# Forward pass of a hybrid state-space, attention and feed-forward network

A Trainium2 kernel in raw Bass, and a series of changes to it. Each change is traced through the code, then its result is given.

The kernel first records every instruction as a lambda in one of five `Queue` objects (PE, V, A, G, SP), and the engine blocks later run them through `play`. Each `do` or `many` returns a pair of semaphore and count, and a later instruction that is given this pair waits for it; a DMA has its own semaphore, counted in steps of 16. Weights stream through two `raw` buffers and are split into high and low parts, and `mm3` multiplies them in three passes into PSUM banks drawn in turn from `dense`. `Slot` and `Ring` hand out banks and temporaries together with the pairs that release them. The residual stays in `X`, and its eight planes are stored to `out` as the last gate finishes them.

## The inputs

The reference program's inputs, by name, type and shape:

~~~text
x: float32 [1, 512, 1024]
c: float32 [1, 1024]
ada_w: float32 [2, 1024, 3072]
ada_b: float32 [2, 3072]
norm_g: float32 [2, 1024]
m_in_w: float32 [1, 1024, 5152]
m_conv_w: float32 [1, 4, 3072]
m_conv_b: float32 [1, 3072]
m_dt_bias: float32 [1, 32]
m_a_log: float32 [1, 32]
m_d: float32 [1, 32]
m_norm_g: float32 [1, 2048]
m_out_w: float32 [1, 2048, 1024]
kv_ada_w: float32 [1024, 2048]
kv_ada_b: float32 [2048]
kv_norm_g: float32 [1024]
kv_w: float32 [1024, 2048]
sb_in_w: float32 [1, 1024, 2048]
sb_out_w: float32 [1, 1024, 1024]
final_g: float32 [1024]
p_2: float32 [1, 1, 512, 256]
norm_mix_g_2: float32 [1, 1024]
w_in_2: float32 [1, 1024, 5632]
hgrn_lb_logits_2: float32 [1, 512]
hgrn_onorm_g_2: float32 [1, 128]
attn_qnorm_g_2: float32 [1, 64]
attn_knorm_g_2: float32 [1, 64]
attn_rel_bias_2: float32 [1, 8, 257]
w_branch_a_2: float32 [1, 512, 1024]
w_branch_b_2: float32 [1, 512, 1024]
w_out_2: float32 [1, 1024, 1024]
norm_ffn_g_2: float32 [1, 1024]
w_ffn_gate_2: float32 [1, 1024, 2816]
w_ffn_up_2: float32 [1, 1024, 2816]
w_ffn_down_2: float32 [1, 2816, 1024]
norm_ple_g_2: float32 [1, 1024]
w_ple_gate_2: float32 [1, 1024, 1024]
w_ple_proj_2: float32 [1, 256, 1024]
~~~

## The kernel

This version passes the check below. Parts that the changes do not touch are left out, as marked.

~~~python
from contextlib import ExitStack
import numpy as np
import concourse.bass as bass
from concourse import mybir
F32 = mybir.dt.float32
F32R = mybir.dt.float32r
U8 = mybir.dt.uint8
ALU = mybir.AluOpType
ACT = mybir.ActivationFunctionType
AX = mybir.AxisListType.X
S = 512
D = 1024
EPS = 1e-6
DFF = 2816
NB = D // 128
def _cols(name, c0, n, k0=0, kb=8):
    return (name, k0, kb, ((c0, n),))
def weight_plan():
    plan = []
    ada = lambda i, c: ("ada_w", i, 8, ((c, 256),))
    for c in range(0, 2048, 256):
        plan.append(("ada", ada(0, c)))
    plan.append(("dt", ("m_in_w", 0, 8, ((5120, 32), (0, 96)))))
    for g in range(4):
        plan.append(("bc", ("m_in_w", 0, 8, ((4096 + 128 * g, 128), (4608 + 128 * g, 128)))))
        for i in range(2):
            plan.append(("xs", _cols("m_in_w", 2048 + 512 * g + 256 * i, 256)))
        for i in range(2):
            plan.append(("z", _cols("m_in_w", 512 * g + 256 * i, 256)))
        if g < 4:
            plan.append(("ada", ada(0, 2048 + 256 * g)))
    for half in range(2):
        for i in range(4):
            plan.append(("out", _cols("m_out_w", 256 * i, 256, 8 * half)))
            if half == 0:
                plan.append(("ada", ("kv_ada_w", 0, 8, ((512 * i, 256),))))
                plan.append(("ada", ("kv_ada_w", 0, 8, ((512 * i + 256, 256),))))
    for i in range(8):
        plan.append(("kv", _cols("kv_w", 256 * i, 256)))
        plan.append(("ada", ada(1, 256 * i)))
    for i in range(4):
        plan.append(("q", _cols("sb_in_w", 256 * i, 256)))
        plan.append(("ada", ada(1, 2048 + 256 * i)))
    for i in range(4):
        plan.append(("sz", _cols("sb_in_w", 1024 + 256 * i, 256)))
    for i in range(4):
        plan.append(("so", _cols("sb_out_w", 256 * i, 256)))
    for i in range(18):
        plan.append(("in2", _cols("w_in_2", 256 * i, 256)))
    for i in range(2):
        plan.append(("wa", _cols("w_branch_a_2", 512 * i, 512, 0, 4)))
    for i in range(2):
        plan.append(("in2", _cols("w_in_2", 4608 + 512 * i, 256)))
        plan.append(("in2", _cols("w_in_2", 4864 + 512 * i, 256)))
        plan.append(("wb", _cols("w_branch_b_2", 512 * i, 512, 0, 4)))
    for i in range(4):
        plan.append(("wo2", _cols("w_out_2", 256 * i, 256)))
    for i in range(11):
        plan.append(("fg", _cols("w_ffn_gate_2", 256 * i, 256)))
        plan.append(("fu", _cols("w_ffn_up_2", 256 * i, 256)))
    for i in range(4):
        for k0, kb in ((0, 8), (8, 8), (16, 6)):
            plan.append(("fd", _cols("w_ffn_down_2", 256 * i, 256, k0, kb)))
    plan.append(("pp", _cols("w_ple_proj_2", 0, 1024, 0, 2)))
    for i in range(4):
        plan.append(("pg", _cols("w_ple_gate_2", 256 * i, 256)))
    return plan
def chunk_words(spec):
    return spec[2] * sum(n for _, n in spec[3])
VEC = [("c", 8), ("ada_b", 48), ("norm_g", 16), ("conv_w", 96), ("conv_b", 24), ("m_d", 16),
       ("m_norm_g", 16), ("kv_ada_b", 16), ("kv_norm_g", 8), ("final_g", 8), ("mix_g", 8),
       ("lb", 4), ("onorm", 1), ("qn", 1), ("kn", 1), ("ffn_g", 8), ("ple_g", 8), ("dtb", 1), ("alog", 1)]
CON = [("ident", 128), ("ones", 128), ("bones", 128), ("cmask", 128), ("smask", 512), ("amask", 128)]
def offsets(table):
    out, at = {}, 0
    for name, n in table:
        out[name] = (at, n)
        at += n
    return out, at
VOFF, VLEN = offsets(VEC)
COFF, CLEN = offsets(CON)
class Queue:
    def __init__(self, name, sem):
        self.name, self.sem, self.n, self.items, self.seen = name, sem, 0, [], {}
    def wait(self, *after):
        for t in after:
            if t is None:
                continue
            if isinstance(t, list):
                self.wait(*t)
                continue
            sem, value = t
            if self.seen.get(id(sem), 0) < value:
                self.seen[id(sem)] = value
                self.items.append((None, sem, value))
    def do(self, fn, *after):
        self.wait(*after)
        self.n += 1
        self.items.append((fn, self.sem, 1))
        return (self.sem, self.n)
    def many(self, fns, *after):
        self.wait(*after)
        for fn in fns[:-1]:
            self.items.append((fn, None, 0))
        self.n += 1
        self.items.append((fns[-1], self.sem, 1))
        return (self.sem, self.n)
    def last(self):
        return (self.sem, self.n) if self.n else None
    def dma(self, fn, sem, count, *after):
        self.wait(*after)
        self.items.append((fn, sem, 16))
        return (sem, 16 * count)
    def play(self, eng):
        for fn, sem, value in self.items:
            if fn is None:
                eng.wait_ge(sem, value)
            else:
                i = fn(eng)
                if sem is not None:
                    i.then_inc(sem, value)
class Slot:
    def __init__(self, ap):
        self.ap, self.rel = ap, []
    def take(self):
        r, self.rel = self.rel, []
        return r
class Ring:
    def __init__(self, slots):
        self.slots, self.i = slots, -1
    def next(self):
        self.i += 1
        return self.slots[self.i % len(self.slots)]
def program(nc, wstream, vec, con, masks, xT, pT, rbx, out, scratch):
    ctx = ExitStack()
    with ctx:
        sbt = lambda n, shape, dt=F32, c=ctx: c.enter_context(nc.sbuf_tensor(n, shape, dt))
        sem = lambda n: ctx.enter_context(nc.semaphore(n))
        PE, V, A, G, SP = (Queue(n, sem("s_" + n)) for n in ("pe", "dve", "act", "pool", "sp"))
        RAW = 2
# ... lines 141 to 143 left out
        X = sbt("X", [128, NB, S])
        HH = sbt("HH", [128, NB, S], F32R)
        HL = sbt("HL", [128, NB, S], F32R)
        cv = sbt("cv", [128, VLEN])
        cc = sbt("cc", [128, CLEN])
        mk = sbt("mk", [128, 7, 128], U8)
        ada = sbt("ada", [128, 64])
        G1 = sbt("G1", [128, 32])
        cact = sbt("cact", [128, 8])
        accs = [Slot(sbt(f"acc{i}", [128, 256])) for i in range(2)]
        R = sbt("R", [128, S])
        tmpr = Ring([Slot(sbt(f"tmp{i}", [128, S])) for i in range(3)])
        banks = [ctx.enter_context(nc.psum_tensor(f"bank{i}", [128, S], F32)) for i in range(8)]
        dense = Ring([Slot(b) for b in banks[:3]])
        aux = [Slot(b) for b in banks[3:]]
        vcol = lambda name: cv[:, VOFF[name][0]:VOFF[name][0] + VOFF[name][1]]
        ccol = lambda name: cc[:, COFF[name][0]:COFF[name][0] + COFF[name][1]]
        ident, ones, bones = ccol("ident"), ccol("ones"), ccol("bones")
        cmask, smask, amask = ccol("cmask"), ccol("smask"), ccol("amask")
        ld = []
        m0, m1 = tmpr.slots[0], tmpr.slots[1]
        for n, (dst, src) in enumerate(((cv[:, :], vec), (cc[:, :], con), (m0.ap[:, :], masks[:, 0:512]),
                                        (m1.ap[:, 0:384], masks[:, 512:896]))):
            ld.append(A.dma(lambda e, d=dst, s=src: e.dma_start(d, s), sem(f"s_ld{n}"), 1))
        t_x = A.dma(lambda e: e.dma_start(X[:, :, :], xT), sem("s_ldx"), 1)
        t_vec, t_con = ld[0:2]
        m0.rel = [V.do(lambda e: e.tensor_copy(mk[:, 0:4, :], m0.ap[:, :].rearrange("p (a b) -> p a b", a=4)), ld[2])]
        m1.rel = [V.do(lambda e: e.tensor_copy(mk[:, 4:7, :], m1.ap[:, 0:384].rearrange("p (a b) -> p a b", a=3)), ld[3])]
        t_mk = m1.rel[0]
        plan = weight_plan()
        starts, at = [], 0
        for _, spec in plan:
            starts.append(at)
            at += 128 * chunk_words(spec)
        s_raw = [sem(f"s_raw{i}") for i in range(RAW)]
        raw_rel = [[] for _ in range(RAW)]
        w_rel = [[], []]
        st = {"dma": 0, "split": 0, "use": 0, "pair": 0}
        loaded, split = {}, {}
        def emit_dma(upto):
            while st["dma"] <= min(upto, len(plan) - 1):
                i = st["dma"]
                n = chunk_words(plan[i][1])
                r = i % RAW
                src = wstream[starts[i]:starts[i] + 128 * n].rearrange("(p n) -> p n", p=128)
                loaded[i] = SP.dma(lambda e, r=r, n=n, src=src: e.dma_start(raw[:, r, 0:n], src),
                                   s_raw[r], i // RAW + 1, raw_rel[r])
                raw_rel[r] = []
                st["dma"] += 1
# ... lines 193 to 210 left out
        def use(kind):
            i = st["use"]
            assert plan[i][0] == kind, (plan[i], kind)
            st["use"] += 1
            emit_split(i)
            emit_split(i + 1)
            emit_dma(i + 1)
            return i
        def ada_chunk(col, bias, bank):
            i = use("ada")
            r = i % RAW
# ... lines 222 to 237 left out
        def next_bias(i):
            if i < 12:
                return 2 * i, cv[:, VOFF["ada_b"][0] + 2 * i:VOFF["ada_b"][0] + 2 * i + 2]
            if i < 20:
                o = VOFF["kv_ada_b"][0] + 2 * (i - 12)
                return 2 * i, cv[:, o:o + 2]
            o = VOFF["ada_b"][0] + 24 + 2 * (i - 20)
            return 2 * i, cv[:, o:o + 2]
        ada_at = [0]
        def ada_step():
            col, bias = next_bias(ada_at[0])
            ada_at[0] += 1
            return ada_chunk(col, bias, dense.next())
        def mm3(i, kb0, n0, n1, ncols, h, bank_ap, t0, t1, kfirst, klast, token_major):
            b = split[i][0]
# ... lines 253 to 255 left out
            wl = wlo[:, b, 0:kb * ncols].rearrange("p (k n) -> p k n", k=kb)
            fns = []
            for k in range(kb):
                for m, (w, x) in enumerate(((wh, hh), (wh, hl), (wl, hh))):
                    wa, xa = w[:, k, n0:n1], x[:, kb0 + k, t0:t1]
                    l, r = (xa, wa) if token_major else (wa, xa)
                    fns.append(lambda e, l=l, r=r, o=bank_ap, s=(kfirst and k == 0 and m == 0),
                               z=(klast and k == kb - 1 and m == 2): e.matmul(o, l, r, start=s, stop=z))
            return fns
        def block(i, j, ncols, h, ht, bank, first=True, last=True, kb0=0):
            fns = mm3(i, kb0, 128 * j, 128 * j + 128, ncols, h, bank.ap[:, :], 0, S, first, last, False)
            t = PE.many(fns, split[i][1], split[i][2], ht, bank.take() if first else None)
            w_rel[split[i][0]] = [t]
            return t
        def block_tok(i, tb, ncols, h, ht, bank, half, first):
            fns = mm3(i, 0, 0, ncols, ncols, h, bank.ap[:, 256 * half:256 * half + ncols],
                      128 * tb, 128 * tb + 128, True, True, True)
            t = PE.many(fns, split[i][1], split[i][2], ht, bank.take() if first else None)
            w_rel[split[i][0]] = [t]
            return t
        def sumsq(src, n, bank, after, onesm=None, pre=None):
            onesm = ones if onesm is None else onesm
            t = None
            for k in range(n):
                q = tmpr.next()
                sk = src(k)
                ts = A.do(lambda e, q=q, sk=sk: e.activation(q.ap[:, :], sk, ACT.Square), after[k], q.take())
                t = PE.do(lambda e, q=q, k=k, onesm=onesm: e.matmul(bank.ap[:, :], onesm, q.ap[:, :], start=(k == 0),
                                                       stop=(k == n - 1)),
                          ts, t_con, bank.take() if k == 0 else None)
                q.rel = [t]
            return t
        def rsqrt(bank, count, dst, after, free):
            t = A.do(lambda e: e.activation(dst, bank.ap[:, :], ACT.Ln, scale=1.0 / count, bias=eps_ap), after,
                     t_eps, free)
            bank.rel = [t]
            return A.do(lambda e: e.activation(dst, dst, ACT.Exp, scale=-0.5), t)
        lnexp = lambda: A.items.append((lambda e: e.preload_act_table_set("natural_log_exp_and_others"), None, 0))
        exptanh = lambda: A.items.append((lambda e: e.preload_act_table_set("exp_and_others"), None, 0))
        def modulated(gains, shift, hfree, xt, rt):
            out_t = []
            for k in range(NB):
                q = tmpr.next()
                t = V.do(lambda e, q=q, k=k: e.scalar_tensor_tensor(
                    q.ap[:, :], X[:, k, :], gains[:, k:k + 1], R[:, :], ALU.mult, ALU.mult), xt, rt, q.take())
# ... lines 301 to 304 left out
                else:
                    th = A.do(lambda e, q=q, k=k: e.activation(
                        HH[:, k, :], q.ap[:, :], ACT.Identity, bias=shift[:, k:k + 1]), t, hfree)
                    tl = V.do(lambda e, q=q, k=k: e.scalar_tensor_tensor(
                        HL[:, k, :], q.ap[:, :], shift[:, k:k + 1], HH[:, k, :].bitcast(F32),
                        ALU.add, ALU.subtract), t, th, hfree)
                q.rel = [th, tl]
                out_t.append([th, tl])
            return out_t
        def fence(*queues):
            marks = [q.last() for q in (PE, V, A, G)]
            for q in queues or (V, A, G):
                q.wait(*[m for m in marks if m])
            return marks
        def gain(dst, g, scale, t):
            return V.do(lambda e: e.scalar_tensor_tensor(dst, scale, 1.0, g, ALU.add, ALU.mult), t, t_vec)
        eps = sbt("eps", [128, 1])
        eps_ap = eps[:, 0:1]
        t_eps = V.do(lambda e: e.memset(eps[:, :], EPS))
        sg = sbt("sg", [128, 8])
        t = A.do(lambda e: e.activation(sg[:, :], vcol("c"), ACT.Sigmoid), t_vec)
        t_c = V.do(lambda e: e.tensor_tensor(cact[:, :], sg[:, :], vcol("c"), ALU.mult), t, t_vec)
        lnexp()
        for _ in range(8):
            t_ada = ada_step()
        tg = gain(G1[:, 0:8], cv[:, VOFF["norm_g"][0]:VOFF["norm_g"][0] + 8], ada[:, 8:16], t_ada)
        t = sumsq(lambda k: X[:, k, :], NB, aux[0], [t_x] * NB)
        rt = rsqrt(aux[0], D, R[:, :], t, None)
# ... lines 333 to 336 left out
        Y = psb("Y", [128, 16, S])
        XS = [psb(f"XS{i}", [128, 4, S]) for i in range(2)]
        BC = [psb(f"BC{i}", [128, 2, S]) for i in range(2)]
        AC = psb("AC", [128, 8, S])
        E = psb("E", [128, 8, 128])
        EA = psb("EA", [128, 4, 128])
        XD = [psb(f"XD{i}", [128, 8, 64]) for i in range(2)]
        XW = psb("XW", [128, 8, 64])
        BT = psb("BT", [128, 128])
        CB = psb("CB", [128, 128])
        YT = psb("YT", [128, 4, 128])
        ST = psb("ST", [128, 8, 64])
        U = [Slot(psb(f"U{i}", [128, S + 3])) for i in range(2)]
        cbh = psb("cbh", [128, 24])
        WE = psb("WE", [128, 4, 8])
        EL = psb("EL", [128, 4, 8])
        dtk = psb("dtk", [128, 4, 32])
        atk = psb("atk", [128, 4, 32])
        i = use("dt")
        bank = dense.next()
        fns = mm3(i, 0, 0, 128, 128, (HH, HL), bank.ap[:, :], 0, S, True, True, False)
        t = PE.many(fns, split[i][1], split[i][2], ht[:], bank.take())
        w_rel[split[i][0]] = [t]
        xb, dd, ac = (YT[0:32, :, :].rearrange("p a b -> p (a b)"), EA[0:32, :, :].rearrange("p a b -> p (a b)"),
                      E[0:32, 0:4, :].rearrange("p a b -> p (a b)"))
        dtb, alog = cv[0:32, VOFF["dtb"][0]:VOFF["dtb"][0] + 1], cv[0:32, VOFF["alog"][0]:VOFF["alog"][0] + 1]
        tb_ = V.do(lambda e, bank=bank: e.tensor_scalar(xb, bank.ap[0:32, :], dtb, None, ALU.add), t)
        bank.rel = [tb_]
        t = A.do(lambda e: e.activation(dd, xb, ACT.Abs), tb_)
        t = A.do(lambda e: e.activation(dd, dd, ACT.Exp, scale=-1.0), t)
        t = A.do(lambda e: e.activation(dd, dd, ACT.Ln, bias=1.0), t)
        t_dt = V.do(lambda e: e.scalar_tensor_tensor(dd, xb, 0.0, dd, ALU.max, ALU.add), t)
        aneg = cbh[0:32, 0:1]
        t = A.do(lambda e: e.activation(sg[0:32, 0:1], alog, ACT.Exp), t_c)
        t = V.do(lambda e: e.tensor_scalar(xb, dd, sg[0:32, 0:1], -1.0, ALU.mult, ALU.mult), t, t_dt)
        for c in range(4):
            t_ac = V.do(lambda e, c=c: e.tensor_tensor_scan(
                ac[:, 128 * c:128 * c + 128], smask[0:32, 0:128], xb[:, 128 * c:128 * c + 128], 0.0,
                ALU.mult, ALU.add), t, t_con)
        s_sc = sem("s_sc")
        t_sc = SP.dma(lambda e: e.dma_start(scratch, ac), s_sc, 1, t_ac)
        bank = dense.next()
        fns = []
        for n, src in ((0, dd), (1, ac)):
            for c in range(4):
                o = 128 * n + 32 * c
                fns.append(lambda e, o=o, src=src, c=c, b=bank: e.transpose(
                    b.ap[:, o:o + 32], src[:, 128 * c:128 * c + 128], ident[0:32, 0:32]))
        t = PE.many(fns, t_ac, t_dt, t_con, bank.take())
        t1 = V.do(lambda e, b=bank: e.tensor_copy(dtk[:, :, :], b.ap[:, 0:128].rearrange("p (c h) -> p c h", c=4)), t)
        t_tk = V.do(lambda e, b=bank: e.tensor_copy(atk[:, :, :], b.ap[:, 128:256].rearrange("p (c h) -> p c h", c=4)), t)
        bank.rel = [t1, t_tk]
        for u in U:
            t_u = V.do(lambda e, u=u: e.memset(u.ap[:, 0:3], 0.0))
            u.rel = [t_u]
        t_cbh = V.do(lambda e: e.tensor_scalar(cbh[:, :], vcol("conv_b"), 0.5, None, ALU.mult), t_vec)
        exptanh()
        def conv_silu(bank, t, blk, dst, free):
            u = next_u()
            tu = A.do(lambda e: e.activation(u.ap[:, 3:S + 3], bank.ap[:, :], ACT.Copy, scale=0.5), t, u.take())
            bank.rel = [tu]
            q = tmpr.next()
            w = lambda j: cv[:, VOFF["conv_w"][0] + 24 * j + blk:VOFF["conv_w"][0] + 24 * j + blk + 1]
            t = V.do(lambda e: e.tensor_scalar(q.ap[:, :], u.ap[:, 3:S + 3], w(3), cbh[:, blk:blk + 1],
                                               ALU.mult, ALU.add), tu, t_cbh, q.take())
# ... lines 402 to 412 left out
        next_u = uring.next
        def twice_silu(bank, t, dst, free):
            h = tmpr.next()
            ta = A.do(lambda e: e.activation(h.ap[:, :], bank.ap[:, :], ACT.Tanh, scale=0.5), t, h.take())
            t = V.do(lambda e: e.scalar_tensor_tensor(dst, h.ap[:, :], 1.0, bank.ap[:, :], ALU.add, ALU.mult), ta, free)
            bank.rel = [t]
            h.rel = [t]
            return t
        def twice_silu_into(q, bank, t):
            ta = A.do(lambda e: e.activation(q.ap[:, :], bank.ap[:, :], ACT.Tanh, scale=0.5), t, q.take())
            t = V.do(lambda e: e.scalar_tensor_tensor(q.ap[:, :], q.ap[:, :], 1.0, bank.ap[:, :], ALU.add, ALU.mult), ta)
            bank.rel = [t]
            return t
        H = (HH, HL)
# ... lines 427 to 463 left out
        def ssd(g):
# ... lines 465 to 518 left out
            def finish(c, r):
# ... lines 520 to 523 left out
                for h in range(8):
                    q, o = h // 2, 64 * (h % 2)
                    fns.append(lambda e, h=h, q=q, o=o: e.matmul(
                        bd.ap[o:o + 64, 128 * q:128 * q + 128], xd[:, h, :], E[:, h, :], start=True, stop=True))
                td = PE.many(fns, r["m"], r["xd"], bd.take())
                prev["e"] = td
                prev[("xd", c % 2)] = td
# ... lines 531 to 535 left out
                if c < 3:
# ... lines 537 to 542 left out
                    else:
                        t = V.do(lambda e: e.tensor_tensor(
                            ST[:, :, :], ST[:, :, :], EL[:, c, :].unsqueeze(2).to_broadcast([128, 8, 64]), ALU.mult),
                            to, tel)
                        t = V.do(lambda e: e.tensor_tensor(ST[:, :, :], ST[:, :, :], bsv, ALU.add), t, ts)
                    bs.rel = [t]
                    prev["st"] = t
                else:
                    prev["sto"] = to
                bdv = bd.ap[:, :].rearrange("p (q t) -> p q t", q=4)
                if c > 0:
                    bov = bo.ap[:, :].rearrange("p (q t) -> p q t", q=4)
                    t = V.do(lambda e: e.tensor_tensor(YT[:, :, :], bov, EA[:, :, :], ALU.mult), to, r["ea"])
                    bo.rel = [t]
                    prev["ea"] = t
                    t = V.do(lambda e: e.tensor_tensor(YT[:, :, :], bdv, YT[:, :, :], ALU.add), t, td)
                    bd.rel = [t]
                    yv = YT
                else:
                    t, yv = td, bdv
                for q in range(4):
                    tt = V.do(lambda e, q=q, yv=yv: e.scalar_tensor_tensor(
                        xs[:, q, cs], xs[:, q, cs], cv[:, VOFF["m_d"][0] + 4 * g + q:VOFF["m_d"][0] + 4 * g + q + 1],
                        yv[:, q, :], ALU.mult, ALU.add), t)
                if c == 0:
                    bd.rel = [tt]
                return tt
            r = prep(0)
            yield
            for c in range(4):
                tt = finish(c, r)
                if c < 3:
                    r = prep(c + 1)
                yield
# ... lines 577 to 579 left out
            for q in range(4):
                done.append(V.do(lambda e, q=q: e.scalar_tensor_tensor(
                    Y[:, 4 * g + q, :], xs[:, q, :], 0.5, Y[:, 4 * g + q, :], ALU.mult, ALU.mult), tt, y_t[g][q]))
            xs_rel[p] = [done[-1]]
            ssd_done[g] = done
            yield
        def interleave(*gens):
            live = [list(g) for g in gens]
            while live:
                for g in list(live):
                    for _ in range(g[1]):
                        try:
                            next(g[0])
                        except StopIteration:
                            live.remove(g)
                            break
# ... lines 596 to 599 left out
        def group_norm(g, hfree):
# ... lines 601 to 612 left out
            return marks
        def split_act(src, hi, lo, t, free, eng=None):
            th = A.do(lambda e: e.activation(hi, src, ACT.Copy), t, free)
            tl = (eng or V).do(lambda e: e.tensor_tensor(lo, src, hi.bitcast(F32), ALU.subtract), t, th, free)
            return [th, tl]
        xt = [t_x] * NB
        def residual(bank, t, k, gcol):
            if gcol is None:
                r = V.do(lambda e: e.tensor_tensor(X[:, k, :], bank.ap[:, :], X[:, k, :], ALU.add), t, xt[k])
            else:
                r = V.do(lambda e: e.scalar_tensor_tensor(X[:, k, :], bank.ap[:, :], ada[:, gcol + k:gcol + k + 1],
                                                          X[:, k, :], ALU.mult, ALU.add), t, xt[k])
            bank.rel = [r]
            xt[k] = r
            return r
        hfree = PE.last()
        marks0 = group_norm(0, hfree) + group_norm(1, hfree)
        def out_proj(half, hts):
            for i4 in range(4):
                i = use("out")
                for j in range(2):
                    bank = dense.next()
                    t = block(i, j, 256, H, hts, bank)
                    residual(bank, t, 2 * i4 + j, 16)
                    yield
                if half == 0:
                    ada_step()
                    ada_step()
                    yield
# ... lines 642 to 650 left out
        KT = psb("KT", [128, NB, S])
        VT = psb("VT", [128, 4, D])
        QT = psb("QT", [128, NB, S])
        OZ = psb("OZ", [128, NB, S])
# ... lines 655 to 803 left out
        OA = psb("OA", [128, 2, 4, S], F32R)
        QB = psb("QB", [128, 4, S])
        KB = psb("KB", [128, 4, S])
        VB = psb("VB", [128, 4, 512])
        ph2 = ExitStack()
        psb2 = lambda n, shape, dt=F32: sbt(n, shape, dt, ph2)
        HQ = psb2("HQ", [128, 4, S])
        HK = psb2("HK", [128, 4, S])
        HT = [psb2("HT0", [128, 4 * S]), psb2("HT1", [128, 2 * S])]
        HI = psb2("HI", [128, 4, 512])
        GG = psb2("GG", [128, 4, S])
        AD = psb2("AD", [128, 4, 4, 128])
# ... lines 816 to 990 left out
        OFF = [psb2("OFF", [128, 4, 128])] + [
# ... lines 992 to 1000 left out
        BW = Ring([Slot(psb2(f"BW{i}", [128, S])) for i in range(2)])
        PS = Ring([Slot(psb2(f"PS{i}", [128, S])) for i in range(3)])
        PT = Ring([Slot(psb2(f"PT{i}", [128, 4, 128])) for i in range(2)])
        OB = psb2("OB", [128, 2, 4, S], F32R)
        SGA = psb2("SGA", [128, 8, S])
        SGB = psb2("SGB", [128, 4, S])
        sm = Ring([Slot(psb2(f"sm{i}", [128, 4])) for i in range(4)])
        for src, marks, gname in ((QB, qbt, "qn"), (KB, kbt, "kn")):
            for n in range(4):
                b = aux[n % 2]
                t = sumsq(lambda k: src[:, n, :], 1, b, [marks[n]], onesm=bones)
                r = tmpr.next()
                rt = rsqrt(b, 64, r.ap[:, :], t, r.take())
                marks[n] = V.do(lambda e, n=n, r=r, src=src, gname=gname: e.scalar_tensor_tensor(
                    src[:, n, :], src[:, n, :], vcol(gname), r.ap[:, :], ALU.mult, ALU.mult), rt, t)
                r.rel = [marks[n]]
        s_bw = [sem("s_bw0"), sem("s_bw1")]
        bw = {}
        def load_bias(h):
            b = BW.next()
            t = SP.dma(lambda e: e.dma_start(b.ap[:, :], rbx[h]), s_bw[h % 2], h // 2 + 1, b.take(), t_fence)
            t = G.do(lambda e: e.memset(b.ap[0:64, 448:512], -1e30), t)
            bw[h] = (b, t)
        t_fence = [q.last() for q in (V, A, G, PE)]
        def band_unit(h, tb):
# ... lines 1026 to 1031 left out
            a, m = PS.next(), sm.next()
            av = a.ap[:, 0:hi]
            if tb == 0:
                if h == 0:
                    load_bias(0)
                if h + 1 < 8:
                    load_bias(h + 1)
            b, tb_ = bw[h]
            t = V.do(lambda e: e.scalar_tensor_tensor(av, z, 0.125, b.ap[:, S - hi:S], ALU.mult, ALU.add),
                     tz, tb_, a.take())
            bz.rel = [t]
            if tb == 3:
                b.rel = [t]
            t = V.do(lambda e, m=m: e.tensor_reduce(m.ap[:, 0:1], av, AX, ALU.max), t, m.take())
            t = V.do(lambda e, m=m: e.tensor_scalar(m.ap[:, 1:2], m.ap[:, 0:1], -1.0, None, ALU.mult), t)
            t = A.do(lambda e, m=m: e.activation(av, av, ACT.Exp, bias=m.ap[:, 1:2], accum_out=m.ap[:, 2:3]), t)
            yield
            t = V.do(lambda e, m=m: e.reciprocal(m.ap[:, 3:4], m.ap[:, 2:3]), t)
            t = V.do(lambda e, m=m: e.tensor_scalar(av, av, m.ap[:, 3:4], None, ALU.mult), t)
            m.rel = [t]
            bt = tbanks.next()
            tt = PE.many([lambda e, s=s: e.transpose(bt.ap[:, 128 * s:128 * s + 128], av[:, 128 * s:128 * s + 128], ident)
                          for s in range(tb + 1)], t, bt.take())
            a.rel = [tt]
            at = PT.next()
            tc = A.do(lambda e: e.activation(at.ap[:, 0:tb + 1, :], bt.ap[:, 0:hi].rearrange("p (s t) -> p s t", t=128),
                                             ACT.Copy), tt, at.take())
            bt.rel = [tc]
            yield
            ob = aux[4]
            free = ob.take() if (o == 0 and tb == 0) else None
# ... lines 1063 to 1066 left out
            if o == 64 and tb == 3:
                q = tmpr.next()
                t = A.do(lambda e: e.activation(q.ap[:, :], ob.ap[:, :], ACT.Copy), tp, q.take())
                ob.rel = [t]
# ... lines 1071 to 1073 left out
        obt = []
        sga = {}
        def gate(i, j, dst, free):
            bank = dense.next()
            t = block(i, j, 256, H, ht[:], bank)
            t = A.do(lambda e: e.activation(dst, bank.ap[:, :], ACT.Tanh, scale=0.5), t, free)
            bank.rel = [t]
            return t
        def gates_a():
            for i4 in range(4):
                i = use("in2")
                for j in range(2):
                    n = 2 * i4 + j
                    sga[n] = gate(i, j, SGA[:, n, :], None)
                    yield
        exptanh()
        interleave((pipelined([band_unit(h, tb) for h in range(8) for tb in range(4)], 3), 4), (gates_a(), 1))
        for i2 in range(2):
            i = use("wa")
            for j in range(4):
                n = 4 * i2 + j
                bank = dense.next()
                t = block(i, j, 512, (OA[:, 0, :, :], OA[:, 1, :, :]), oat, bank)
                sga[n] = V.do(lambda e, n=n, bank=bank: e.scalar_tensor_tensor(
                    SGA[:, n, :], SGA[:, n, :], 1.0, bank.ap[:, :], ALU.add, ALU.mult), t, sga[n])
                bank.rel = [sga[n]]
        sgb_free = [None] * 4
        for i2 in range(2):
            tg = []
            for c in range(2):
                i = use("in2")
                for j in range(2):
                    tg.append(gate(i, j, SGB[:, 2 * c + j, :], sgb_free[2 * c + j]))
            i = use("wb")
            for j in range(4):
                n = 4 * i2 + j
                bank = dense.next()
                t = block(i, j, 512, (OB[:, 0, :, :], OB[:, 1, :, :]), obt, bank)
                t = V.do(lambda e, j=j, bank=bank: e.scalar_tensor_tensor(
                    SGB[:, j, :], SGB[:, j, :], 1.0, bank.ap[:, :], ALU.add, ALU.mult), t, tg[j])
                bank.rel = [t]
                sga[n] = V.do(lambda e, n=n, j=j: e.tensor_tensor(SGA[:, n, :], SGB[:, j, :], SGA[:, n, :], ALU.add), t, sga[n])
                sgb_free[j] = sga[n]
        hfree = PE.last()
        marks = []
        for n in range(NB):
            t = V.do(lambda e, n=n: e.tensor_scalar(SGA[:, n, :], SGA[:, n, :], 0.5, None, ALU.mult), sga[n])
            marks.append(split_act(SGA[:, n, :], HH[:, n, :], HL[:, n, :], t, hfree))
        for i4 in range(4):
            i = use("wo2")
            for j in range(2):
                bank = dense.next()
                t = block(i, j, 256, H, marks, bank)
                residual(bank, t, 2 * i4 + j, None)
        lnexp()
        t = sumsq(lambda k: X[:, k, :], NB, aux[0], xt)
        rt = rsqrt(aux[0], D, R[:, :], t, V.last())
        ht = modulated(vcol("ffn_g"), None, PE.last(), xt, rt)
        exptanh()
# ... lines 1133 to 1136 left out
        FH = psb("FH", [128, 22, S], F32R)
        FL = psb("FL", [128, 22, S], F32R)
        ft = []
        for i11 in range(11):
            ig = use("fg")
            bg = []
            for j in range(2):
                bank = dense.next()
                t = block(ig, j, 256, H, ht[:], bank)
                q = tmpr.next()
                bg.append((q, twice_silu_into(q, bank, t)))
            iu = use("fu")
# ... lines 1149 to 1174 left out
        PF = psb("PF", [128, 2, S])
        PR = psb("PR", [128, 2, 2, S], F32R)
        PP = psb("PP", [128, 8, S])
# ... lines 1178 to 1188 left out
        for i4 in range(4):
            i = use("pg")
            for j in range(2):
                n = 2 * i4 + j
                bank = dense.next()
                t = block(i, j, 256, H, ht[:], bank)
                q = tmpr.next()
                ta = A.do(lambda e, q=q, bank=bank: e.activation(q.ap[:, :], bank.ap[:, :], ACT.Sigmoid), t, q.take())
                bank.rel = [ta]
                t = V.do(lambda e, q=q, n=n: e.tensor_tensor(q.ap[:, :], q.ap[:, :], PP[:, n, :], ALU.mult), ta, ppt[n])
                t = V.do(lambda e, q=q, n=n: e.tensor_tensor(X[:, n, :], X[:, n, :], q.ap[:, :], ALU.add), t, xt[n])
                q.rel = [t]
                SP.dma(lambda e, n=n: e.dma_start(out[128 * n:128 * n + 128, :], X[:, n, :]), s_out, n + 1, t)
# ... lines 1202 to 1206 left out
        def _(e):
            SP.play(e)
        @blk.tensor
        def _(e):
            PE.play(e)
        @blk.vector
        def _(e):
            V.play(e)
        @blk.scalar
        def _(e):
            A.play(e)
        @blk.gpsimd
        def _(e):
            G.play(e)
def columns(v):
    v = v.reshape(-1, 128)
    return v.T
def constants():
    i = np.arange(128)
    s, t = i[:, None], i[None, :]
    ident = (s == t).astype(np.float32)
    bones = ((s // 64) == (t // 64)).astype(np.float32)
    cmask = (s <= t).astype(np.float32)
    smask = (np.arange(512)[None, :] - 384 < s - 1).astype(np.float32)
    amask = (t < s).astype(np.float32)
    con = np.concatenate([ident, np.ones((128, 128), np.float32), bones, cmask, smask, amask], axis=1)
    masks = np.stack([((s // (2 * m)) == (t // (2 * m))) & ((s // m) % 2 == 0) & ((t // m) % 2 == 1)
                      for m in (1, 2, 4, 8, 16, 32, 64)], axis=1).astype(np.float32).reshape(128, 896)
    return np.ascontiguousarray(con), np.ascontiguousarray(masks)
def kernel(**inputs):
    import concourse.bacc as _bacc
    from concourse.bass_utils import run_bass_kernel_spmd as _run
    a = {k: np.asarray(v) for k, v in inputs.items()}
    parts = []
    for _, (name, k0, kb, cols) in weight_plan():
        w = a[name]
        if name == "ada_w":
            w, k0 = w[k0], 0
        elif w.ndim == 3:
            w = w[0]
        w = w[128 * k0:128 * (k0 + kb)]
        w = np.concatenate([w[:, c:c + n] for c, n in cols], axis=1)
        parts.append(w.reshape(kb, 128, -1).transpose(1, 0, 2).reshape(-1))
    wstream = np.concatenate(parts)
    first = np.zeros((2, 128), np.float32)
    first[0, 0:32] = a["m_dt_bias"][0]
    first[1, 0:32] = a["m_a_log"][0]
    vec = np.concatenate([
        columns(a["c"]), columns(a["ada_b"]), columns(a["norm_g"]), columns(a["m_conv_w"]),
        columns(a["m_conv_b"]), columns(np.repeat(a["m_d"][0], 64)), columns(a["m_norm_g"]),
        columns(a["kv_ada_b"]), columns(a["kv_norm_g"]), columns(a["final_g"]), columns(a["norm_mix_g_2"]),
        columns(a["hgrn_lb_logits_2"]), columns(a["hgrn_onorm_g_2"]),
        columns(np.tile(a["attn_qnorm_g_2"][0], 2)), columns(np.tile(a["attn_knorm_g_2"][0], 2)),
        columns(a["norm_ffn_g_2"]), columns(a["norm_ple_g_2"]), first.T], axis=1)
    con, masks = constants()
    xT = a["x"][0].T.reshape(8, 128, 512).transpose(1, 0, 2)
    pT = a["p_2"][0, 0].T.reshape(2, 128, 512).transpose(1, 0, 2)
    q, j = np.arange(128)[:, None], np.arange(512)[None, :]
    rbx = a["attn_rel_bias_2"][0][:, np.clip(q - j + 384, -128, 128) + 128]
    arrays = {"wstream": wstream, "vec": vec, "con": con, "masks": masks, "xT": xT, "pT": pT, "rbx": rbx}
    arrays = {k: np.ascontiguousarray(v) for k, v in arrays.items()}
    nc = _bacc.Bacc("TRN2", target_bir_lowering=False, num_devices=1)
    aps = {k: nc.dram_tensor(k, v.shape, mybir.dt.from_np(v.dtype), kind="ExternalInput").ap()
           for k, v in arrays.items()}
    out = nc.dram_tensor("out", (1024, 512), F32, kind="ExternalOutput").ap()
    scratch = nc.dram_tensor("scratch", (32, 512), F32, kind="Internal").ap()
    program(nc, out=out, scratch=scratch, **aps)
    r = _run(nc, [arrays], core_ids=[0])
    return np.ascontiguousarray(r.results[0]["out"].T).reshape(1, 512, 1024)
~~~

## The check

Each version is built for the chip and then run in the instruction-level simulator with its race detector on. The run must end, and the outputs must be finite and agree with the reference within bounds. A version can fail by a data race (a PSUM bank conflict among them), a semaphore race, a deadlock, NaN or inf, wrong values, a read of memory that it has not written, or a refusal by the build. The simulator fills memory that was never written with NaN and refuses most reads of bytes that still belong to an earlier tile.

## Change 1, to the kernel above

~~~diff
--- before.py
+++ after.py
@@ -1,3 +1,4 @@
+import types
 from contextlib import ExitStack
 import numpy as np
 import concourse.bass as bass
@@ -79,6 +80,9 @@
     return out, at
 VOFF, VLEN = offsets(VEC)
 COFF, CLEN = offsets(CON)
+def bound(fn):
+    cells = tuple(types.CellType(c.cell_contents) for c in fn.__closure__ or ())
+    return types.FunctionType(fn.__code__, fn.__globals__, fn.__name__, fn.__defaults__, cells)
 class Queue:
     def __init__(self, name, sem):
         self.name, self.sem, self.n, self.items, self.seen = name, sem, 0, [], {}
@@ -96,20 +100,20 @@
     def do(self, fn, *after):
         self.wait(*after)
         self.n += 1
-        self.items.append((fn, self.sem, 1))
+        self.items.append((bound(fn), self.sem, 1))
         return (self.sem, self.n)
     def many(self, fns, *after):
         self.wait(*after)
         for fn in fns[:-1]:
-            self.items.append((fn, None, 0))
+            self.items.append((bound(fn), None, 0))
         self.n += 1
-        self.items.append((fns[-1], self.sem, 1))
+        self.items.append((bound(fns[-1]), self.sem, 1))
         return (self.sem, self.n)
     def last(self):
         return (self.sem, self.n) if self.n else None
     def dma(self, fn, sem, count, *after):
         self.wait(*after)
-        self.items.append((fn, sem, 16))
+        self.items.append((bound(fn), sem, 16))
         return (sem, 16 * count)
     def play(self, eng):
         for fn, sem, value in self.items:
@@ -360,7 +364,7 @@
         xb, dd, ac = (YT[0:32, :, :].rearrange("p a b -> p (a b)"), EA[0:32, :, :].rearrange("p a b -> p (a b)"),
                       E[0:32, 0:4, :].rearrange("p a b -> p (a b)"))
         dtb, alog = cv[0:32, VOFF["dtb"][0]:VOFF["dtb"][0] + 1], cv[0:32, VOFF["alog"][0]:VOFF["alog"][0] + 1]
-        tb_ = V.do(lambda e, bank=bank: e.tensor_scalar(xb, bank.ap[0:32, :], dtb, None, ALU.add), t)
+        tb_ = V.do(lambda e: e.tensor_scalar(xb, bank.ap[0:32, :], dtb, None, ALU.add), t)
         bank.rel = [tb_]
         t = A.do(lambda e: e.activation(dd, xb, ACT.Abs), tb_)
         t = A.do(lambda e: e.activation(dd, dd, ACT.Exp, scale=-1.0), t)
@@ -561,7 +565,7 @@
                 else:
                     t, yv = td, bdv
                 for q in range(4):
-                    tt = V.do(lambda e, q=q, yv=yv: e.scalar_tensor_tensor(
+                    tt = V.do(lambda e, q=q: e.scalar_tensor_tensor(
                         xs[:, q, cs], xs[:, q, cs], cv[:, VOFF["m_d"][0] + 4 * g + q:VOFF["m_d"][0] + 4 * g + q + 1],
                         yv[:, q, :], ALU.mult, ALU.add), t)
                 if c == 0:
@@ -1042,12 +1046,12 @@
             bz.rel = [t]
             if tb == 3:
                 b.rel = [t]
-            t = V.do(lambda e, m=m: e.tensor_reduce(m.ap[:, 0:1], av, AX, ALU.max), t, m.take())
-            t = V.do(lambda e, m=m: e.tensor_scalar(m.ap[:, 1:2], m.ap[:, 0:1], -1.0, None, ALU.mult), t)
-            t = A.do(lambda e, m=m: e.activation(av, av, ACT.Exp, bias=m.ap[:, 1:2], accum_out=m.ap[:, 2:3]), t)
+            t = V.do(lambda e: e.tensor_reduce(m.ap[:, 0:1], av, AX, ALU.max), t, m.take())
+            t = V.do(lambda e: e.tensor_scalar(m.ap[:, 1:2], m.ap[:, 0:1], -1.0, None, ALU.mult), t)
+            t = A.do(lambda e: e.activation(av, av, ACT.Exp, bias=m.ap[:, 1:2], accum_out=m.ap[:, 2:3]), t)
             yield
-            t = V.do(lambda e, m=m: e.reciprocal(m.ap[:, 3:4], m.ap[:, 2:3]), t)
-            t = V.do(lambda e, m=m: e.tensor_scalar(av, av, m.ap[:, 3:4], None, ALU.mult), t)
+            t = V.do(lambda e: e.reciprocal(m.ap[:, 3:4], m.ap[:, 2:3]), t)
+            t = V.do(lambda e: e.tensor_scalar(av, av, m.ap[:, 3:4], None, ALU.mult), t)
             m.rel = [t]
             bt = tbanks.next()
             tt = PE.many([lambda e, s=s: e.transpose(bt.ap[:, 128 * s:128 * s + 128], av[:, 128 * s:128 * s + 128], ident)
@@ -1094,7 +1098,7 @@
                 n = 4 * i2 + j
                 bank = dense.next()
                 t = block(i, j, 512, (OA[:, 0, :, :], OA[:, 1, :, :]), oat, bank)
-                sga[n] = V.do(lambda e, n=n, bank=bank: e.scalar_tensor_tensor(
+                sga[n] = V.do(lambda e: e.scalar_tensor_tensor(
                     SGA[:, n, :], SGA[:, n, :], 1.0, bank.ap[:, :], ALU.add, ALU.mult), t, sga[n])
                 bank.rel = [sga[n]]
         sgb_free = [None] * 4
@@ -1109,15 +1113,15 @@
                 n = 4 * i2 + j
                 bank = dense.next()
                 t = block(i, j, 512, (OB[:, 0, :, :], OB[:, 1, :, :]), obt, bank)
-                t = V.do(lambda e, j=j, bank=bank: e.scalar_tensor_tensor(
+                t = V.do(lambda e: e.scalar_tensor_tensor(
                     SGB[:, j, :], SGB[:, j, :], 1.0, bank.ap[:, :], ALU.add, ALU.mult), t, tg[j])
                 bank.rel = [t]
-                sga[n] = V.do(lambda e, n=n, j=j: e.tensor_tensor(SGA[:, n, :], SGB[:, j, :], SGA[:, n, :], ALU.add), t, sga[n])
+                sga[n] = V.do(lambda e: e.tensor_tensor(SGA[:, n, :], SGB[:, j, :], SGA[:, n, :], ALU.add), t, sga[n])
                 sgb_free[j] = sga[n]
         hfree = PE.last()
         marks = []
         for n in range(NB):
-            t = V.do(lambda e, n=n: e.tensor_scalar(SGA[:, n, :], SGA[:, n, :], 0.5, None, ALU.mult), sga[n])
+            t = V.do(lambda e: e.tensor_scalar(SGA[:, n, :], SGA[:, n, :], 0.5, None, ALU.mult), sga[n])
             marks.append(split_act(SGA[:, n, :], HH[:, n, :], HL[:, n, :], t, hfree))
         for i4 in range(4):
             i = use("wo2")
~~~

Queue.do, many and dma now store each lambda through bound, which copies its closure cells when it is queued, and several lambdas lose the default arguments that fixed bank, yv, m, n or j. Two things are to be checked: whether every closure variable of a queued lambda already holds its intended value when bound copies it, and whether each lambda without defaults reaches bound before its loop moves on.

`bound` fills each new cell from `c.cell_contents` and keeps `fn.__defaults__`, so a lambda plays with what its names held inside `do`, `many` or `dma`. The tiles themselves are not copied, only the references. `rsqrt` names `eps_ap`, which is assigned far below its `def`, but the first call, `rt = rsqrt(aux[0], D, R[:, :], t, None)`, stands below `eps_ap = eps[:, 0:1]`, so the cell is filled. The names in `split_act`, `residual` and `sumsq` are parameters, locals or tiles of `program`, all set before the queueing call.

The lambda behind `tb_` is queued after the "dt" draw of `bank` and before the draw for the transposes. `yv` is set by the branch directly above its loop, and `q` stays a default. `a, m = PS.next(), sm.next()` sets `m` in each generator frame before the lambdas that name it are queued. In the "wa", "wb" and halving loops `V.do` is called in the loop body, so each pass copies its own `n`, `j` and `bank` before the loop advances: eight halvings take `n` from 0 to 7. Every waited pair still belongs to the buffer that its lambda names.

Verdict: it passes the check.

Result: the version passed the check.

## Change 2, to the kernel above

~~~diff
--- before.py
+++ after.py
@@ -1094,7 +1094,7 @@
                 n = 4 * i2 + j
                 bank = dense.next()
                 t = block(i, j, 512, (OA[:, 0, :, :], OA[:, 1, :, :]), oat, bank)
-                sga[n] = V.do(lambda e, n=n, bank=bank: e.scalar_tensor_tensor(
+                sga[n] = V.do(lambda e: e.scalar_tensor_tensor(
                     SGA[:, n, :], SGA[:, n, :], 1.0, bank.ap[:, :], ALU.add, ALU.mult), t, sga[n])
                 bank.rel = [sga[n]]
         sgb_free = [None] * 4
~~~

The V lambda that combines SGA[:, n, :] with the "wa" product now takes n and bank from the enclosing scope instead of from default arguments. Two things are to be checked: whether n and bank, when V.play calls the lambda, still have the values of the iteration that queued it, and whether the bank it reads is the one that the wait on t and bank.rel protect.

`Queue.do` stores the bare lambda, and `V.play` calls it after `program` has recorded everything. `n` and `bank` are locals of `program`; the last printed loop, over "pg", leaves `n = 2 * i4 + j` at 7 and `bank` at its last draw. All eight "wa" combinations therefore read and write `SGA[:, 7, :]`, in place of planes 0 to 7.

Take j = 0 and j = 1. The second reads the plane that the first has just written. It waits for `t`, its PE block, and for `sga[1]`, still the gate's A count. That PE block waits for `split[i]` and `oat`, fixed before the j loop, and for the next of the three `dense` banks in the ring, not the one that j = 0 releases. No wait carries the first combination's V count.

The Trainium skill's page "VectorE: DVE Perf Modes" says that consecutive Vector instructions do not make a read-after-write safe without a semaphore. `bank` is a second fault: one bank serves all eight reads while the waits follow three. The unordered access to plane 7 stands at the second combination, whichever bank that is.

Verdict: it fails with a data race.

Result: the version failed with a data race.

~~~text
RaceCondition: Single-core race (core 0)
READ(SGA) without proper synchronization with prior op WRITE(SGA) which is DVE instruction #1425, but this READ is only synchronized with DVE instructions through #1423.
Prior Instruction I-11411 : DVE TensorScalarPtr wait:S[s_pe]>=645 out=[dt.float32@SGA_set+3584:[[4096, 128], [1, 512]]] in=[dt.float32@SGA_set+3584:[[4096, 128], [1, 512]], 1, dt.float32@bank1_set:[[512, 128], [1, 512]]] op0=AluOpType.add reverse0=False op1=AluOpType.mult reverse1=False apply_transpose=False is_tensor_scalar_addr=False is_scalar_tensor_tensor=True is_tensor_tensor_scan=False negate_second_output=False  update:S[s_dve]++1
[cut]
~~~

## Change 3, to the kernel above

~~~diff
--- before.py
+++ after.py
@@ -1117,7 +1117,7 @@
         hfree = PE.last()
         marks = []
         for n in range(NB):
-            t = V.do(lambda e, n=n: e.tensor_scalar(SGA[:, n, :], SGA[:, n, :], 0.5, None, ALU.mult), sga[n])
+            t = V.do(lambda e: e.tensor_scalar(SGA[:, n, :], SGA[:, n, :], 0.5, None, ALU.mult), sga[n])
             marks.append(split_act(SGA[:, n, :], HH[:, n, :], HL[:, n, :], t, hfree))
         for i4 in range(4):
             i = use("wo2")
@@ -1227,7 +1227,8 @@
     ident = (s == t).astype(np.float32)
     bones = ((s // 64) == (t // 64)).astype(np.float32)
     cmask = (s <= t).astype(np.float32)
-    smask = (np.arange(512)[None, :] - 384 < s - 1).astype(np.float32)
+    smask = np.ones((128, 512), np.float32)
+    smask[:, 384:] = (t < s - 1)
     amask = (t < s).astype(np.float32)
     con = np.concatenate([ident, np.ones((128, 128), np.float32), bones, cmask, smask, amask], axis=1)
     masks = np.stack([((s // (2 * m)) == (t // (2 * m))) & ((s // m) % 2 == 0) & ((t // m) % 2 == 1)
~~~

The lambda that halves SGA[:, n, :] takes n from the enclosing scope instead of a default argument, and smask is built from ones with its last 128 columns overwritten. Two things are to be checked: whether each of the eight halvings addresses its own n when V.play calls it, and whether smask equals the former array at every element, on both sides of column 384.

The halving lambda is stored bare, and `n` is a local of `program` that the "pg" loop leaves at 7 before any `play`. So all eight halvings read and write `SGA[:, 7, :]`, while their waits remain `sga[0]` to `sga[7]`.

The last V instruction queued before them is the sum for i2 = 1, j = 3, which writes `SGA[:, 7, :]`. It waits for `t`, the combination just ahead of it, so V's `seen` count stops one short of the sum itself. The first halving passes `sga[0]`, a much lower V count, and `Queue.wait` appends nothing. It reads plane 7 directly behind the instruction that writes it, with no semaphore between. The Trainium skill's page "VectorE: DVE Perf Modes" states that program order on this engine does not make such a read safe.

In `smask`, columns from 384 on agree: both test `t < s - 1`. At column 383 the former test is -1 < s - 1, false in row 0, where the new array holds 1. That second fault alters only values, which are compared after the run; the unordered read is met during it.

Verdict: it fails with a data race.

Result: the version failed with a data race.

~~~text
RaceCondition: Single-core race (core 0)
READ(SGA) without proper synchronization with prior op WRITE(SGA) which is DVE instruction #1448, but this READ is only synchronized with DVE instructions through #1447.
Prior Instruction I-11465 : DVE TensorTensor wait:S[s_dve]>=1447 out=[dt.float32@SGA_set+3584:[[4096, 128], [1, 512]]] in=[dt.float32@SGB_set+1536:[[2048, 128], [1, 512]], dt.float32@SGA_set+3584:[[4096, 128], [1, 512]]] op=AluOpType.add  update:S[s_dve]++1
[cut]
~~~

## Change 4, on top of change 1

~~~diff
--- before.py
+++ after.py
@@ -113,7 +113,7 @@
         return (self.sem, self.n) if self.n else None
     def dma(self, fn, sem, count, *after):
         self.wait(*after)
-        self.items.append((bound(fn), sem, 16))
+        self.items.append((fn, sem, 16))
         return (sem, 16 * count)
     def play(self, eng):
         for fn, sem, value in self.items:
@@ -284,7 +284,7 @@
                 q = tmpr.next()
                 sk = src(k)
                 ts = A.do(lambda e, q=q, sk=sk: e.activation(q.ap[:, :], sk, ACT.Square), after[k], q.take())
-                t = PE.do(lambda e, q=q, k=k, onesm=onesm: e.matmul(bank.ap[:, :], onesm, q.ap[:, :], start=(k == 0),
+                t = PE.do(lambda e, q=q, k=k: e.matmul(bank.ap[:, :], onesm, q.ap[:, :], start=(k == 0),
                                                        stop=(k == n - 1)),
                           ts, t_con, bank.take() if k == 0 else None)
                 q.rel = [t]
~~~

Queue.dma stores its lambda without bound again, and the matmul lambda in sumsq takes onesm from its closure instead of a default argument. Two things are to be checked: whether every variable a DMA lambda leaves to its closure, such as b and h in load_bias, is unchanged between queueing and play, and whether the onesm that bound copies is the matrix meant for that sumsq call.

`load_bias` sets `b = BW.next()` as a local and takes `h` as a parameter. Each call makes fresh cells, and nothing in the call assigns either name after `SP.dma`, so at `play` the lambda still names its own slot and `rbx[h]`. The constant loads fix `d` and `s` as defaults, `emit_dma` fixes `r`, `n` and `src`, and the store to `out` fixes `n`. What those and the load of `X` leave to closures, such as `X`, `raw`, `xT` and `out`, names whole tensors. `ac` is bound once, and `AC` is another name. The version it starts from rewrote no DMA lambda, so their text is that of the kernel above, whose `dma` stores them bare and is stated to pass.

In `sumsq`, `onesm = ones if onesm is None else onesm` stands before the loop and is the only assignment. `PE.do` still calls `bound`, which copies that cell while the call is running. The calls with `src` QB or KB pass `bones`; the calls over `X` pass nothing and get `ones`. `q` and `k`, which do change per pass, remain defaults. Each matmul gets its own matrix and its own temporary.

Verdict: it passes the check.

Result: the version passed the check.
